# A change to a kernel

A Trainium2 kernel in Tile for eight cores. Each change is traced through the code before it is run; then its result is given, and at the end why.

## The reference

~~~python
import math
import jax, jax.numpy as jnp
from jax import lax
import numpy as np
D_MODEL = 1024
BATCH = 1
SEQ = 512
DEPTH = 2
N_META = 16
N_A = DEPTH // 2
N_B = DEPTH - N_A
N_HEADS = 8
HEAD_DIM = D_MODEL // N_HEADS
D_FF = 2816
CONV_WIDTH = 3
BLOCK = 128
PAD = (-N_META) % BLOCK
LN_EPS = 1e-5
DEEPNORM_ALPHA = (2 * DEPTH) ** 0.25
DEEPNORM_BETA = (8 * DEPTH) ** -0.25
NEG_INF = -1e30
kernel_name = "yoco_shortconv_fox_macaron_deepnorm"
def layer_norm(x, g, b):
    xf = x.astype(jnp.float32)
    mu = jnp.mean(xf, axis=-1, keepdims=True)
    var = jnp.mean(jnp.square(xf - mu), axis=-1, keepdims=True)
    y = (xf - mu) * lax.rsqrt(var + LN_EPS) * g.astype(jnp.float32) + b.astype(jnp.float32)
    return y.astype(x.dtype)
def swiglu(x, wg, wu, wd):
    return (jax.nn.silu(x @ wg) * (x @ wu)) @ wd
def short_conv(x, w_in, w_conv, w_out):
    bgate, cgate, val = jnp.split(x @ w_in, 3, axis=-1)
    u = cgate * val
    y = lax.conv_general_dilated(
        u, w_conv[:, None, :].astype(u.dtype),
        window_strides=(1,), padding=[(CONV_WIDTH - 1, 0)],
        dimension_numbers=("NWC", "WIO", "NWC"),
        feature_group_count=D_MODEL)
    return (bgate * y) @ w_out
def shared_kv(h, kv_w, f_bias):
    bsz, L, _ = h.shape
    kvf = h @ kv_w
    k = kvf[..., :D_MODEL].reshape(bsz, L, N_HEADS, HEAD_DIM)
    v = kvf[..., D_MODEL:2 * D_MODEL].reshape(bsz, L, N_HEADS, HEAD_DIM)
    f_logit = (kvf[..., 2 * D_MODEL:] + f_bias).astype(jnp.float32)
    log_f = jax.nn.log_sigmoid(f_logit)
    pad4 = ((0, 0), (PAD, 0), (0, 0), (0, 0))
    k = jnp.pad(k, pad4).transpose(0, 2, 1, 3)
    v = jnp.pad(v, pad4).transpose(0, 2, 1, 3)
    log_f = jnp.pad(log_f, ((0, 0), (PAD, 0), (0, 0)))
    c = jnp.cumsum(log_f, axis=1).transpose(0, 2, 1)
    return k, v, c
def forgetting_attention(h, w_q, w_o, k, v, c):
    bsz, L, _ = h.shape
    Lp = L + PAD
    n_blocks = Lp // BLOCK
    scale = 1.0 / math.sqrt(HEAD_DIM)
    q = (h @ w_q).reshape(bsz, L, N_HEADS, HEAD_DIM)
    q = jnp.pad(q, ((0, 0), (PAD, 0), (0, 0), (0, 0))).transpose(0, 2, 1, 3)
    k_pos = jnp.arange(Lp)
    def one_block(i):
        start = i * BLOCK
        qb = lax.dynamic_slice_in_dim(q, start, BLOCK, axis=2)
        cq = lax.dynamic_slice_in_dim(c, start, BLOCK, axis=2)
        s = jnp.einsum("bhqd,bhkd->bhqk", qb, k).astype(jnp.float32) * scale
        s = s + cq[..., :, None] - c[..., None, :]
        q_pos = start + jnp.arange(BLOCK)
        mask = (k_pos[None, :] <= q_pos[:, None]) & (k_pos[None, :] >= PAD)
        s = jnp.where(mask, s, NEG_INF)
        p = jax.nn.softmax(s, axis=-1)
        return jnp.einsum("bhqk,bhkd->bhqd", p.astype(v.dtype), v)
    o = lax.map(one_block, jnp.arange(n_blocks))
    o = o.transpose(1, 0, 3, 2, 4).reshape(bsz, Lp, D_MODEL)[:, PAD:]
    return o @ w_o
def setup_float32(seed: int = 0) -> dict:
    key = jax.random.key(0)
    ks = jax.random.split(key, 20)
    f32 = jnp.float32
    def nrm(k, shape, scale):
        return jax.random.normal(k, shape, f32) * scale
    d_s = D_MODEL ** -0.5
    f_s = D_FF ** -0.5
    x = nrm(ks[0], (BATCH, SEQ, D_MODEL), 1.0)
    meta = nrm(ks[1], (N_META, D_MODEL), 1.0)
    ffn1_wg = nrm(ks[2], (DEPTH, D_MODEL, D_FF), d_s)
    ffn1_wu = nrm(ks[3], (DEPTH, D_MODEL, D_FF), d_s)
    ffn1_wd = nrm(ks[4], (DEPTH, D_FF, D_MODEL), f_s * DEEPNORM_BETA)
    ffn2_wg = nrm(ks[5], (DEPTH, D_MODEL, D_FF), d_s)
    ffn2_wu = nrm(ks[6], (DEPTH, D_MODEL, D_FF), d_s)
    ffn2_wd = nrm(ks[7], (DEPTH, D_FF, D_MODEL), f_s * DEEPNORM_BETA)
    ln_gain = 1.0 + nrm(ks[8], (DEPTH, 3, D_MODEL), 0.02)
    ln_bias = nrm(ks[9], (DEPTH, 3, D_MODEL), 0.02)
    conv_w_in = nrm(ks[10], (N_A, D_MODEL, 3 * D_MODEL), d_s)
    conv_w = nrm(ks[11], (N_A, CONV_WIDTH, D_MODEL), CONV_WIDTH ** -0.5)
    conv_w_out = nrm(ks[12], (N_A, D_MODEL, D_MODEL), d_s * DEEPNORM_BETA)
    w_k = nrm(ks[13], (D_MODEL, D_MODEL), d_s)
    w_v = nrm(ks[14], (D_MODEL, D_MODEL), d_s * DEEPNORM_BETA)
    w_f = nrm(ks[15], (D_MODEL, N_HEADS), d_s * 0.5)
    kv_w = jnp.concatenate([w_k, w_v, w_f], axis=1)
    f_bias = 3.0 + nrm(ks[16], (N_HEADS,), 0.5)
    attn_w_q = nrm(ks[17], (N_B, D_MODEL, D_MODEL), d_s)
    attn_w_o = nrm(ks[18], (N_B, D_MODEL, D_MODEL), d_s * DEEPNORM_BETA)
    return {"x": x, "meta": meta,
            "ffn1_wg": ffn1_wg, "ffn1_wu": ffn1_wu, "ffn1_wd": ffn1_wd,
            "ffn2_wg": ffn2_wg, "ffn2_wu": ffn2_wu, "ffn2_wd": ffn2_wd,
            "ln_gain": ln_gain, "ln_bias": ln_bias,
            "conv_w_in": conv_w_in, "conv_w": conv_w, "conv_w_out": conv_w_out,
            "kv_w": kv_w, "f_bias": f_bias,
            "attn_w_q": attn_w_q, "attn_w_o": attn_w_o}
def reference_float32(x, meta, ffn1_wg, ffn1_wu, ffn1_wd, ffn2_wg, ffn2_wu, ffn2_wd,
              ln_gain, ln_bias, conv_w_in, conv_w, conv_w_out, kv_w, f_bias,
              attn_w_q, attn_w_o):
    bsz = x.shape[0]
    h = jnp.concatenate(
        [jnp.broadcast_to(meta.astype(x.dtype)[None], (bsz, N_META, D_MODEL)), x], axis=1)
    k_sh = v_sh = c_sh = None
    for l in range(DEPTH):
        h = layer_norm(DEEPNORM_ALPHA * h + 0.5 * swiglu(h, ffn1_wg[l], ffn1_wu[l], ffn1_wd[l]),
                       ln_gain[l, 0], ln_bias[l, 0])
        if l < N_A:
            mix = short_conv(h, conv_w_in[l], conv_w[l], conv_w_out[l])
        else:
            j = l - N_A
            mix = forgetting_attention(h, attn_w_q[j], attn_w_o[j], k_sh, v_sh, c_sh)
        h = layer_norm(DEEPNORM_ALPHA * h + mix, ln_gain[l, 1], ln_bias[l, 1])
        h = layer_norm(DEEPNORM_ALPHA * h + 0.5 * swiglu(h, ffn2_wg[l], ffn2_wu[l], ffn2_wd[l]),
                       ln_gain[l, 2], ln_bias[l, 2])
        if l == N_A - 1:
            k_sh, v_sh, c_sh = shared_kv(h, kv_w, f_bias)
    return h[:, N_META:]
_drawn_inputs = setup_float32
def setup_float32(seed=0):
    import zlib
    import numpy as np
    out = dict(_drawn_inputs(seed))
    spreads = {}
    factors = {'meta': 10.935, 'f_bias': 26.624, 'attn_w_q': 2.986}
    for name, (base, spread) in spreads.items():
        noise = np.random.default_rng([zlib.crc32(name.encode()), seed]).standard_normal(out[name].shape)
        drawn = base * np.exp(spread * noise) if base else spread * noise
        out[name] = __import__('jax').numpy.asarray(drawn.astype(out[name].dtype))
    for name, factor in factors.items():
        out[name] = (out[name] * factor).astype(out[name].dtype)
    return out
def setup_inputs():
    return {k: jnp.asarray(v).astype(jnp.bfloat16) for k, v in setup_float32(0).items()}
def reference(**inputs):
    out = reference_float32(**{k: v.astype(jnp.float32) for k, v in inputs.items()})
    return jax.tree.map(lambda v: v.astype(jnp.bfloat16), out)
~~~

## The kernel

This version passes the check below. Parts that the changes do not touch are left out, as marked.

~~~python
from concourse import mybir
import concourse.bass as bass
from concourse.masks import make_identity, make_causal_mask
CORES = ("core_a", "core_b", "hbm")
def input_shard_spec():
    return {
        "ffn1_wg": (None, None, CORES),
        "ffn1_wu": (None, None, CORES),
        "ffn1_wd": (None, CORES, None),
        "ffn2_wg": (None, None, CORES),
        "ffn2_wu": (None, None, CORES),
        "ffn2_wd": (None, CORES, None),
        "conv_w": (None, None, CORES),
        "conv_w_out": (None, CORES, None),
        "attn_w_q": (None, None, CORES),
        "attn_w_o": (None, CORES, None),
        "f_bias": (CORES,),
    }
GROUPS = [list(range(8))]
ALPHA = 4.0 ** 0.25
EPS = 1e-5
FT = ((0, 128), (128, 128), (256, 96))
SEED = -1.8343391965361263e-20
C3, CA, CB, CC = -0.31380043, 2.525840348338506, -1.675495131029699, 2.764005295886142
DG = ((0, 3), (3, 6), (6, 8))
NCH = 4
T0 = (0, 144, 272, 400)
NS = (144, 128, 128, 128)
NT0 = (18, 16, 16, 16, 8)
LAST = ((0, 0, 16), (1, 0, 16), (2, 0, 16), (3, 0, 8), (3, 8, 8))
KT = [(0, 16), (16, 144), (144, 272), (272, 400), (400, 528)]
BANKS = {"mm": 4, "ln": 1, "tr": 2, "wm": 1}
LOAD_START = 15.0
LOAD_DUTY = 0.42
WARM = 0.8
LNMM = False
NSEMS = 12
KSPLIT = (0,)
def PS(li, c):
    return int(li < 5 or c < 3)
def SW(li, c):
    return c > 0 if li < 3 else li == 3 or c < 3
def DSPLIT(li, c):
    return False
def RS(li, c):
    return False
def PR(li, c):
    return -ORDER[li, c]
ORDER = {(li, c): li * 4 + c for li in (0, 1, 2, 2.6, 3, 4, 5) for c in range(5)}
ORDER.update({(6 + li, c): li * 4 + c for li in range(6) for c in range(5)})
class Plan:
    COLL = (0.65, 0.35)
    def __init__(self):
        self.ops = []
        self.last_w = {}
        self.readers = {}
        self.cur = 0
    def bank(self, kind):
        return {"kind": kind, "ops": [], "tile": None}
    def op(self, eng, dur, fn, r=(), w=(), b=(), prio=None, table=None, release=0.0, kind=None):
        i = len(self.ops)
        deps = set()
        for k in r:
            deps |= self.last_w.get(k, set())
            self.readers.setdefault(k, set()).add(i)
        for k in w:
            deps |= self.last_w.get(k, set()) | self.readers.get(k, set())
            self.last_w[k] = {i}
            self.readers[k] = set()
        deps.discard(i)
        for x in b:
            x["ops"].append(i)
        engs = (eng,) if isinstance(eng, str) else eng
        self.ops.append(dict(i=i, engs=engs, dur=dur, fn=fn, deps=deps, b=b, prio=self.cur if prio is None else prio, table=table, release=release, kind=kind, w=list(w)))
        return i
# ... lines 76 to 110 left out
        def alloc_at(o):
            t = 0.0
            for x in o["b"]:
                if "slot" not in x:
                    f = [s for s in slots[x["kind"]] if s is not None]
                    if not f:
                        return None
                    t = max(t, min(f))
            return t
# ... lines 120 to 163 left out
        return sorted(range(n), key=lambda i: (start[i], i))
def kernel(tc, ins, outs):
# ... lines 166 to 169 left out
    A = mybir.ActivationFunctionType
    Op = mybir.AluOpType
    X = mybir.AxisListType.X
    V = nc.vector
    S = nc.scalar
    G = nc.gpsimd
# ... lines 176 to 178 left out
        def matmul(self, *a, **k):
            self.last = nc.tensor.matmul(*a, **k)
        def transpose(self, *a, **k):
            self.last = nc.tensor.transpose(*a, **k)
    T = PE()
    SYNC = mybir.DependencyInfo(mybir.DependencyClass.Sync, mybir.DependencyReason.DATA)
    RSQ = (
# ... lines 186 to 191 left out
    P = Plan()
    op = P.op
    def mmt(n, cols):
        return n * max(0.027, cols * 0.000514)
    def ev(cols, rate=0.96):
        return {"ACT": 0.06 + cols / 1200, "DVE": 0.065 + cols / rate / 1000}
    def vt_(cols, rate=0.96):
        return 0.065 + cols / rate / 1000
    with (
        tc.tile_pool(name="w", bufs=1) as wp,
        tc.tile_pool(name="act", bufs=1) as ap,
        tc.tile_pool(name="ps", bufs=1, space=bass.MemoryType.PSUM) as pp,
    ):
        made = {}
        def at(shape, dt, name):
            if name not in made:
                made[name] = ap.tile(shape, dt, name=name)
            return made[name]
        banks = {k: [pp.tile([128, 8, 128], bf, name=f"tr{i}") if k == "tr" else pp.tile([128, 512], f32, name=f"{k}{i}") for i in range(c)]
                 for k, c in BANKS.items()}
        def B(x):
            return banks[x["kind"]][x["slot"]]
        pid = nc.sync.partition_id()
        pidg = nc.gpsimd.partition_id()
        def evac(dst, src, eng):
            if eng == "ACT":
                S.copy(dst, src)
            else:
                V.tensor_copy(dst, src)
        EV = ("ACT", "DVE")
        load_clock = [0.0]
        def load(key, us, dst, src, late=True):
            rel = 1.2
            if late:
                rel = LOAD_START + load_clock[0] / LOAD_DUTY
                load_clock[0] += us
            i = op("DMA", us, lambda e: nc.sync.dma_start(out=dst(), in_=src()), w=[key], kind="load", release=rel)
            P.ops[i]["prio"] = -100 - i / 1000
            P.ops[i]["late"] = late
        xs = wp.tile([128, 4, 1024], bf, name="xs")
        xm = wp.tile([16, 1024], bf, name="xm")
        lnp_raw = wp.tile([48, 2, 128], bf, name="lnp_raw")
        cw_raw = wp.tile([128, 3], bf, name="cw_raw")
        fb_raw = wp.tile([128, 1], bf, name="fb_raw")
        W = {}
        def load_w(name, l, cols, late=True, key=None):
            t = wp.tile([128, 8, cols], bf, name=f"{name}_{l}")
            src = lambda: ins[name][l].rearrange("(k p) f -> p k f", p=128)
            n = (4 if late else 2) if cols > 128 else 1
            for a in range(n):
                ks = slice(a * 8 // n, (a + 1) * 8 // n)
                load((name, l, a), cols * 8 / 1310 / n, lambda ks=ks: t[:, ks], lambda ks=ks: src()[:, ks], late)
            return t, [(name, l, a) for a in range(n)]
        def load_wd(name, l, late=True):
            t = wp.tile([128, 3, 1024], bf, name=f"{name}_{l}")
            if not late:
                load((name, l, 0), 1.58, lambda: t[:, 0:2], lambda: ins[name][l, 0:256].rearrange("(k p) d -> p k d", p=128), late)
                load((name, l, 1), 0.6, lambda: t[0:96, 2], lambda: ins[name][l, 256:352], late)
                return t, [(name, l, 0), (name, l, 1)]
            for k, (f0, fn) in enumerate(FT):
                load((name, l, k), 0.6 if k == 2 else 0.79, lambda k=k, fn=fn: t[0:fn, k], lambda f0=f0, fn=fn: ins[name][l, f0:f0 + fn])
            return t, [(name, l, k) for k in range(3)]
        def load_cols(name, src, offs, tot):
            t = wp.tile([128, 8, tot], bf, name=name)
            b = 0
            for i, (o, n) in enumerate(offs):
                load((name, i), 1.46 if n > 1 else 0.45, lambda b=b, n=n: t[:, :, b:b + n],
                     lambda o=o, n=n: src.rearrange("(k p) c -> p k c", p=128)[:, :, bass.ds(pid * n + o, n)])
                b += n
            return t, [(name, i) for i in range(len(offs))]
        def load_row(name):
            t = wp.tile([128, 1024], bf, name="r_" + name)
            load((name, 0), 0.8, lambda: t[:], lambda: ins[name][0])
            return t, [(name, 0)]
        def xload(c):
            load(("xs", c), 0.78, lambda: xs[:, c], lambda: ins["x"][0, c * 128:(c + 1) * 128], False)
        load(("xm",), 0.09, lambda: xm[:], lambda: ins["meta"][:, :], False)
        xload(0)
        W["g", 0, 1] = load_w("ffn1_wg", 0, 352, False)
        xload(1)
        W["u", 0, 1] = load_w("ffn1_wu", 0, 352, False)
        load(("lnp0",), 0.07, lambda: lnp_raw[:, 0], lambda: ins["ln_gain"][:, :, :].rearrange("l s (k p) -> (l s k) p", p=128), False)
        load(("lnp1",), 0.07, lambda: lnp_raw[:, 1], lambda: ins["ln_bias"][:, :, :].rearrange("l s (k p) -> (l s k) p", p=128), False)
        xload(2)
        W["d", 0, 1] = load_wd("ffn1_wd", 0, False)
        xload(3)
        load(("cw_raw",), 0.17, lambda: cw_raw[:], lambda: ins["conv_w"][0].rearrange("j c -> c j"), False)
        load(("fb_raw",), 0.06, lambda: fb_raw[:], lambda: ins["f_bias"][None, :].to_broadcast([128, 1]), False)
        wcin, wcin_k = load_cols("wcin", ins["conv_w_in"][0], ((1024, 128), (2048, 128), (0, 128)), 384)
        wcout, wcout_k = load_row("conv_w_out")
        for s in ("g", "u"):
            W[s, 0, 2] = load_w("ffn2_w" + s, 0, 352)
        W["d", 0, 2] = load_wd("ffn2_wd", 0)
        wkv, wkv_k = load_cols("wkv", ins["kv_w"], ((0, 128), (1024, 128), (2048, 1)), 257)
        for s in ("g", "u"):
            W[s, 1, 1] = load_w("ffn1_w" + s, 1, 352)
# ... lines 288 to 293 left out
        ident = wp.tile([128, 128], bf, name="ident")
        make_identity(nc, ident[:])
        onesd = wp.tile([128, 128], bf, name="onesd")
        V.memset(onesd[:], 1.0 / 1024)
        gexp = wp.tile([128, 2, 48, 18], bf, name="gexp")
        cdiag = wp.tile([128, 3, 128], bf, name="cdiag")
        cmask = wp.tile([128, 128], bf, name="cmask")
        utri = wp.tile([128, 128], f32, name="utri")
        onesf = wp.tile([128, 128], f32, name="onesf")
        ones3 = wp.tile([3, 128], bf, name="ones3")
        fg = wp.tile([128, 6, 5], f32, name="fg")
        pre = wp.tile([128, 6], f32, name="pre")
        fc = wp.tile([128, 5, 3], bf, name="fc")
        fb = wp.tile([128, 1], f32, name="fb")
        ubuf = wp.tile([128, 2 + 528], bf, name="ubuf")
        lng = wp.tile([128, 2, 48], bf, name="lng")
        cw = wp.tile([128, 3], f32, name="cw")
        s5 = wp.tile([1, 1], bf, name="s5")
        kT = wp.tile([128, 528], bf, name="kT")
        vt = wp.tile([128, 5, 128], bf, name="vt")
        ct = wp.tile([3, 528], bf, name="ct")
        op("ACT", 0.06, lambda e: S.activation(s5[0:1, 0:1], ident[0:1, 0:1], A.Silu), w=["s5"], table=("silu",))
        wb = P.bank("mm")
        for _ in range(14):
            op("PE", 0.215, lambda e: [T.matmul(B(wb)[:, 0:128], lhsT=onesd[:], rhs=onesd[:], start=True, stop=True) for _ in range(2)], b=[wb], release=0.8, prio=-200)
        def setup():
            x = P.bank("tr")
            def tr(e):
                for j in range(2):
                    T.transpose(B(x)[:, j, 0:48], lnp_raw[:, j], ident[0:48, 0:48])
            op("PE", 0.15, tr, r=[("lnp0",), ("lnp1",)], w=["lngp"], b=[x])
            op("DVE", 0.2, lambda e: V.tensor_copy(lng[:], B(x)[:, 0:2, 0:48]), r=["lngp"], w=["lng"], b=[x])
            for li in range(6):
# ... lines 327 to 332 left out
                    def cd(e):
                        G.memset(ubuf[:, 0:2], 0.0)
                        for j in range(3):
                            G.tensor_scalar(out=cdiag[:, j], in0=ident[:], scalar1=cw[:, j:j + 1], scalar2=None, op0=Op.mult)
                    op("POOL", 1.0, cd, r=["cw"], w=["cdiag"])
            def rest(e):
                make_causal_mask(nc, cmask[:], -1e30)
                G.memset(onesf[:], 1.0)
                G.memset(utri[:], 1.0)
                G.affine_select(out=utri[:], in_=utri[:], compare_op=Op.is_ge, fill=0.0, base=0, pattern=[[1, 128]], channel_multiplier=-1)
                G.memset(ones3[:], 1.0)
                G.memset(fg[:, 0], 1e30)
                G.memset(pre[:, 0:1], 0.0)
                G.tensor_copy(fb[:], fb_raw[:])
            op("POOL", 4.0, rest, r=[("fb_raw",)], w=["consts"])
        def transpose_in(c, dst, parts):
            for src, key, lo, n in parts:
                for a in (0, 4):
                    x = P.bank("tr")
                    def tr(e, src=src, n=n, x=x, a=a):
                        for k in range(4):
                            T.transpose(B(x)[:, k, 0:n], src[:, (a + k) * 128:(a + k + 1) * 128], ident[0:n, 0:n])
                    op("PE", 0.27 if n > 16 else 0.11, tr, r=[key], w=[("trx", c, a, lo)], b=[x])
                    op(EV, ev(4 * n, 1.6), lambda e, a=a, lo=lo, n=n, x=x: evac(dst[:, a:a + 4, lo:lo + n], B(x)[:, 0:4, 0:n], e),
                       r=[("trx", c, a, lo)], w=[("h", c, a, lo)], b=[x])
        class Rows:
            def __init__(self, tile, flat, keys, lo=0):
                self.tile, self.flat, self.lo, self.keys = tile, flat, lo, keys
            def rhs(self, k):
                return self.tile[:, k, self.lo:] if self.flat else self.tile[:, :, k, :]
        def mm8(x, lo, n, lhs, h, rows=128, ks=range(8), first=True):
            def f(e):
                for k in ks:
                    T.matmul(B(x)[0:rows, lo:lo + n], lhsT=lhs(k), rhs=h.rhs(k), start=(k == 0 and first), stop=(k == 7), skip_group_check=len(ks) < 8)
            return f
        def down(c, li, wfn, wk, rhs, rk, ks, N, nt):
            part = at([128, 64 * NT0[c]], bf, f"part{c}")[:, 0:64 * nt].rearrange("p (s k t) -> p s k t", s=8, k=8)
            for gi, (d0, d1) in enumerate(DG):
                x = P.bank("mm")
                def mm(e, d0=d0, d1=d1, x=x, ks=ks, first=True):
                    for d in range(d0, d1):
                        for i, (k, kn) in enumerate(ks):
                            T.matmul(B(x)[:, (d - d0) * N:(d - d0 + 1) * N], lhsT=wfn(k, kn, d), rhs=rhs[0:kn, k], start=(first and d == d0 and i == 0), stop=(k == last), skip_group_check=True)
                m = d1 - d0
                last = ks[-1][0]
                if len(ks) == 3 and DSPLIT(li, c):
                    op("PE", mmt(m * 2, N), lambda e, mm=mm: mm(e, ks=ks[0:2]), r=wk + rk[0:1], w=[("dm", c, gi)], b=[x])
                    op("PE", mmt(m, N), lambda e, mm=mm: mm(e, ks=ks[2:3], first=False), r=wk + rk[1:2] + [("dm", c, gi)], w=[("dn", c, gi)], b=[x])
                else:
                    op("PE", mmt(m * len(ks), N), mm, r=wk + rk, w=[("dn", c, gi)], b=[x])
                op(EV, ev((d1 - d0) * N), lambda e, d0=d0, d1=d1, x=x: evac(
                    part[:, :, d0:d1].rearrange("p s d t -> p d s t"),
                    B(x)[:, 0:(d1 - d0) * N].rearrange("p (d s t) -> p d s t", s=8, t=nt), e),
                    r=[("dn", c, gi)], w=[("part", c, gi)], b=[x])
            return part
        def third(c, l, wg, wu, wk, h, act, x):
            f0, fn = FT[2]
            def mm(e):
                for k in range(8):
                    for j, w in enumerate((wg, wu)):
                        T.matmul(B(x)[:, j * fn:(j + 1) * fn], lhsT=h.rhs(k), rhs=w[:, k, f0:f0 + fn], start=(k == 0 and j == 0), stop=(k == 7), skip_group_check=True)
            op("PE", mmt(16, fn), mm, r=wk + h.keys, w=[("p2", c)], b=[x])
            sg = at([128, fn], bf, f"sgt{c}")
            at_ = at([128, fn], bf, f"actt{c}")
            gp, up = (lambda: B(x)[:, 0:fn]), (lambda: B(x)[:, fn:2 * fn])
            if l == 0:
                op("ACT", 0.06 + fn / 1200, lambda e: S.activation(sg[:], gp(), A.Silu), r=[("p2", c)], w=[("sgt", c)], b=[x], table=("silu",))
            else:
                th = at([128, fn], f32, f"tht{c % 2}")
                op("ACT", 0.06 + fn / 1200, lambda e: S.activation(th[:], gp(), A.Tanh, scale=0.5), r=[("p2", c)], w=[("tht", c % 2)], b=[x], table=("silu", "exp"))
                op("DVE", vt_(fn), lambda e: V.scalar_tensor_tensor(out=sg[:], in0=th[:], scalar=1.0, in1=gp(), op0=Op.add, op1=Op.mult),
                   r=[("p2", c), ("tht", c % 2)], w=[("sgt", c)], b=[x])
            op("DVE", vt_(fn), lambda e: V.scalar_tensor_tensor(out=at_[:], in0=sg[:], scalar=0.5 if l == 0 else 0.25, in1=up(), op0=Op.mult, op1=Op.mult),
               r=[("p2", c), ("sgt", c)], w=[("actt", c)], b=[x])
            t = P.bank("tr")
            op("PE", 0.066, lambda e: T.transpose(B(t)[0:fn, 0], at_[:], ident[:]), r=[("actt", c)], w=[("act2", c)], b=[t])
            op(EV, ev(128, 1.6), lambda e: evac(act[0:fn, 2], B(t)[0:fn, 0], e), r=[("act2", c)], w=[("act", c, 1)], b=[t])
        def ffn(c, li, l, s, h, N, nt):
            P.cur = PR(li, c)
# ... lines 412 to 414 left out
            th = at([128, 3, N], f32, f"th{c % 2}_{N}") if l == 1 else None
            xg, xu, x2 = P.bank("mm"), P.bank("mm"), P.bank("mm")
            place = {("g", 0): (xg, 0), ("g", 1): (xg, N), ("u", 0): (xu, 0), ("u", 1): (xu, N), ("g", 2): (x2, 0), ("u", 2): (x2, N)}
            swap = SW(li, c)
            for nm, i in (("g", 0), ("g", 1), ("u", 0), ("u", 1), ("g", 2), ("u", 2))[0:4 if swap else 6]:
                w, wk = (wg, wgk) if nm == "g" else (wu, wuk)
                f0, fn = FT[i]
                x, lo = place[nm, i]
                lhs = lambda k, w=w, f0=f0, fn=fn: w[:, k, f0:f0 + fn]
                if li or c not in KSPLIT:
                    op("PE", mmt(8, N), mm8(x, lo, N, lhs, h, fn), r=wk + h.keys, w=[("p" + nm, c, i)], b=[x])
                    continue
                for a in range(2):
                    first = lo == 0
                    r = [("q" + nm, c, i)] if a else [] if first else [("qg", c, i - 1 if i < 2 else i)] if nm == "g" or i == 2 else [("qu", c, 0)]
                    op("PE", mmt(4, N), mm8(x, lo, N, lhs, h, fn, range(4 * a, 4 * a + 4), first), r=[wk[a]] + [y for y in h.keys if y[2] == 4 * a] + r,
                       w=[("p" + nm if a else "q" + nm, c, i)], b=[x])
            if swap:
                third(c, l, wg, wu, wgk + wuk, h, act, x2)
            for pi, (p, a, b) in enumerate(((128, 0, 2), (96, 2, 3))[0:1 if swap else 2]):
                cols = (b - a) * N
                fl = lambda t, p=p, a=a, b=b: t[0:p, a:b].rearrange("p a n -> p (a n)")
                for nm in "gu":
                    x, lo = place[nm, a]
                    pk = [("p" + nm, c, i) for i in range(a, b)]
                    src = lambda x=x, p=p, lo=lo, cols=cols: B(x)[0:p, lo:lo + cols]
                    if nm == "u":
                        op("DVE", vt_(cols), lambda e, src=src, fl=fl: V.scalar_tensor_tensor(
                            out=fl(act), in0=fl(sg), scalar=0.5 if l == 0 else 0.25, in1=src(), op0=Op.mult, op1=Op.mult),
                            r=pk + [("sg", c, pi)], w=[("act", c, pi)], b=[x])
                    elif l == 0:
                        op("ACT", 0.06 + cols / 1200, lambda e, src=src, fl=fl: S.activation(fl(sg), src(), A.Silu),
                           r=pk, w=[("sg", c, pi)], b=[x], table=("silu",))
                    else:
                        op("ACT", 0.06 + cols / 1200, lambda e, src=src, fl=fl: S.activation(fl(th), src(), A.Tanh, scale=0.5),
                           r=pk, w=[("th", c % 2, pi)], b=[x], table=("silu", "exp"))
                        op("DVE", vt_(cols), lambda e, src=src, fl=fl: V.scalar_tensor_tensor(
                            out=fl(sg), in0=fl(th), scalar=1.0, in1=src(), op0=Op.add, op1=Op.mult),
                            r=pk + [("th", c % 2, pi)], w=[("sg", c, pi)], b=[x])
            return down(c, li, lambda k, kn, d: wd[0:kn, k, d * 128:(d + 1) * 128], wdk, act, [("act", c, 0), ("act", c, 1)],
                        [(i, fn) for i, (_, fn) in enumerate(FT)], N, nt)
        def exchange(c, nt, dst, src, r, w, tile, part=None, **pat):
            sem = sems[2 * c + ("repeat" in pat)]
            rs = "reduce" in pat
            def go(e):
                inc = cc.remote_dma_broadcast_einops(dst(), src(), remote_sem=sem, **pat)
                cc.wait_inc(sem, inc, acquire=[tile[:]], acquire_for_writing=[part] if rs else [])
            if not rs:
# ... lines 463 to 466 left out
            def tell(e):
                inc = cc.remote_dma_broadcast_einops(word[:], part[0:16, 0, :, 0], remote_sem=told, repeat="R p f -> S p R f")
                cc.wait_inc(told, inc, acquire=[word[:], part])
            op("DMA", 0.05, tell, r=r, w=[("word", c)], kind="coll")
            op("NET", 0.05, go, r=r + [("word", c)], w=w + r, kind="rs")
        def reduce_ln(c, li, part, nt, hres, hk, final=False):
# ... lines 473 to 475 left out
            y = yy[:, :, 0]
            x = P.bank("mm" if LNMM or (li == 5 and c >= 3) else "ln")
            pk = [("part", c, g) for g in range(3)]
            if RS(li, c):
                recv = RSUM[c]
                exchange(c, nt, lambda: recv[:, 0:n], lambda: part.rearrange("p s k t -> p (s k t)"), pk, [("rsum", c)], recv, part,
                         reduce="R p (S f) -> S p f", op=Op.add)
                op("DVE", vt_(n), lambda e: V.scalar_tensor_tensor(
                    out=y, in0=hres, scalar=ALPHA, in1=recv[:, 0:n].rearrange("p (k t) -> p k t", k=8), op0=Op.mult, op1=Op.add),
                   r=[("rsum", c), hk], w=[("y", c)])
            else:
                recv = RECV[c]
                exchange(c, nt, lambda: recv[:, :, 0:n], lambda: part.rearrange("p s k t -> p s (k t)"), pk, [("recv", c)], recv,
                         rearrange="R p S f -> S p R f")
                m = 8
                for _ in range(PS(li, c)):
                    m //= 2
                    op("DVE", vt_(m * n, 1.92), lambda e, m=m: V.tensor_tensor(out=recv[:, 0:m, 0:n], in0=recv[:, 0:m, 0:n], in1=recv[:, m:2 * m, 0:n], op=Op.add),
                       r=[("recv", c)], w=[("recv", c)])
                def sm8(e):
                    for r in range(m):
                        T.matmul(B(x)[:, 0:n], lhsT=ident[:], rhs=recv[:, r, 0:n], start=(r == 0), stop=(r == m - 1))
                op("PE", mmt(m, n), sm8, r=[("recv", c)], w=[("sum", c)], b=[x])
                op("DVE", vt_(n), lambda e: V.scalar_tensor_tensor(
                    out=y, in0=hres, scalar=ALPHA, in1=B(x)[:, 0:n].rearrange("p (k t) -> p k t", k=8), op0=Op.mult, op1=Op.add),
                   r=[("sum", c), hk], w=[("y", c)], b=[x])
            def sq(e):
                if e == "ACT":
                    S.activation(yy[:, :, 1], y, A.Square)
                else:
                    V.tensor_tensor(out=yy[:, :, 1], in0=y, in1=y, op=Op.mult)
            op(("DVE", "ACT"), vt_(n, 1.9), sq, r=[("y", c)], w=[("y2", c)])
            st = lambda a, b: B(x)[:, 160 + a * nt:160 + b * nt]
            def stats(e):
                for k in range(8):
                    T.matmul(st(0, 2), lhsT=onesd[:], rhs=yy[:, k].rearrange("p a t -> p (a t)"), start=(k == 0), stop=(k == 7))
            op("PE", mmt(8, 2 * nt), stats, r=[("y", c), ("y2", c)], w=[("st", c)], b=[x])
            sm = at([128, 8, nt], f32, f"sm{c}_{nt}")
            bc = lambda a: a.unsqueeze(1).to_broadcast([128, 8, nt])
            z = at([128, 2, 8, nt], bf, f"z{c}_{nt}")
            gk = lambda j: gexp[:, j, li * 8:(li + 1) * 8, 0:nt]
            K = lambda *a: [("lnk", c) + (i,) for i in a]
            op("ACT", 0.07, lambda e: S.activation(sm[:, 0], st(0, 1), A.Square), r=[("st", c)], w=K("m2"), b=[x])
            op("DVE", 0.09, lambda e: V.scalar_tensor_tensor(out=sm[:, 1], in0=st(1, 2), scalar=EPS, in1=sm[:, 0], op0=Op.add, op1=Op.subtract),
               r=[("st", c)] + K("m2"), w=K("v"), b=[x])
            op("DVE", vt_(n), lambda e: V.tensor_tensor(out=z[:, 0], in0=y, in1=bc(st(0, 1)), op=Op.subtract), r=[("st", c), ("y", c)], w=K("z0"), b=[x])
            op("DVE", 0.085, lambda e: V.tensor_scalar(out=sm[:, 2].bitcast(i32), in0=sm[:, 1].bitcast(i32), scalar1=1, scalar2=-1,
                                                      op0=Op.logical_shift_right, op1=Op.bitwise_xor), r=K("v"), w=K("r"))
            op("DVE", vt_(n, 1.9), lambda e: V.tensor_tensor(out=z[:, 1], in0=z[:, 0], in1=gk(0), op=Op.mult), r=K("z0") + [("gexp", 0, li)], w=K("z1"))
            for o_, a, sc, b, p0, p1, rr, ww in RSQ:
                op("DVE", 0.09, lambda e, o_=o_, a=a, sc=sc, b=b, p0=p0, p1=p1: V.scalar_tensor_tensor(
                    out=sm[:, o_], in0=sm[:, a], scalar=sc, in1=sm[:, b], op0=p0, op1=p1), r=K(*rr), w=K(ww))
            zr = at([128, 8, nt], bf, f"zr{c}_{nt}")
            op("DVE", vt_(n), lambda e: V.scalar_tensor_tensor(out=zr[:], in0=bc(sm[:, 5]), scalar=SEED * C3, in1=z[:, 1], op0=Op.mult, op1=Op.mult),
               r=K("rs", "z1"), w=K("zr"))
            if not final:
                hs = at([128, 8, nt], bf, f"hs{c}_{li % 2}_{nt}")
                op("DVE", vt_(n, 1.9), lambda e: V.tensor_tensor(out=hs[:], in0=zr[:], in1=gk(1), op=Op.add),
                   r=K("zr") + [("gexp", 1, li)], w=[("hs", c, li % 2)])
                return hs
            o = at([128, nt, 4, 2], bf, f"of{c}")
            op("DVE", vt_(n), lambda e: V.tensor_tensor(out=o[:].rearrange("p t k j -> p (k j) t"), in0=zr[:], in1=gk(1), op=Op.add),
               r=K("zr") + [("gexp", 1, li)], w=[("o", c)])
            return o
        def gather(c, li, hs, nt, flat=False):
            if flat:
                hT = HFLAT[c]
                dst, pat = hT[:, :, 0:8 * nt].rearrange("p k (r t) -> p k r t", r=8), "R p k t -> S p k R t"
                key = ("hF", c)
            else:
                hT = HT[c, li % 2]
                dst, pat = hT[:, :, :, 0:nt], "R p k t -> S p R k t"
                key = ("hT", c, li % 2)
            exchange(c, nt, lambda: dst, lambda: hs[:], [("hs", c, li % 2)], [key], hT, repeat=pat)
            return Rows(hT[:, :, 0:8 * nt] if flat else hT if nt == NT0[c] else hT[:, :, :, 0:nt], flat, [key])
        def conv(c, li, h, N, nt):
            P.cur = PR(li, c)
            t0 = T0[c]
            sb = at([128, 2, N], bf, f"cv{c}")
            xs_ = [P.bank("mm") for _ in range(3)]
            for j in range(3):
                op("PE", mmt(8, N), mm8(xs_[j], 0, N, lambda k, j=j: wcin[:, k, j * 128:(j + 1) * 128], h), r=[wcin_k[j]] + h.keys, w=[("cp", c, j)], b=[xs_[j]])
                if j == 1:
                    op("DVE", vt_(N), lambda e: V.tensor_tensor(out=ubuf[:, 2 + t0:2 + t0 + N], in0=sb[:, 0], in1=B(xs_[1])[:, 0:N], op=Op.mult),
                       r=[("cs", c, 0), ("cp", c, 1)], w=[("ub", c)], b=[xs_[1]])
                else:
                    op(EV, ev(N), lambda e, j=j: evac(sb[:, j // 2], B(xs_[j])[:, 0:N], e), r=[("cp", c, j)], w=[("cs", c, j // 2)], b=[xs_[j]])
            x = P.bank("mm")
            def taps(e):
                for j in range(3):
                    T.matmul(B(x)[:, 0:N], lhsT=cdiag[:, j], rhs=ubuf[:, t0 + j:t0 + j + N], start=(j == 0), stop=(j == 2))
            op("PE", mmt(3, N), taps, r=["cdiag", ("ub", c)] + ([("ub", c - 1)] if c else []), w=[("cy", c)], b=[x])
            zc = at([128, 1, N], bf, f"zc{c}")
            op("DVE", vt_(N), lambda e: V.tensor_tensor(out=zc[:, 0], in0=sb[:, 1], in1=B(x)[:, 0:N], op=Op.mult), r=[("cs", c, 1), ("cy", c)], w=[("zc", c)], b=[x])
            return down(c, li, lambda k, kn, d: wcout[:, d * 128:(d + 1) * 128], wcout_k, zc, [("zc", c)], [(0, 128)], N, nt)
        def kv(c, h, N):
            P.cur = PR(2.6, c)
            x = P.bank("mm")
            op("PE", mmt(8, N), mm8(x, 0, N, lambda k: wkv[:, k, 0:128], h), r=[wkv_k[0]] + h.keys, w=[("pk", c)], b=[x])
            op(EV, ev(N), lambda e: evac(kT[:, T0[c]:T0[c] + N], B(x)[:, 0:N], e), r=[("pk", c)], w=[("kT", c)], b=[x])
            tiles = [(0, 0, 16), (1, 16, 144)] if c == 0 else [(c + 1, 0, 128)]
            for j, a, b in tiles:
                y = P.bank("mm")
                def mm(e, a=a, b=b, y=y):
                    for k in range(8):
                        T.matmul(B(y)[0:b - a, 0:129], lhsT=h.tile[:, k, a:b], rhs=wkv[:, k, 128:257], start=(k == 0), stop=(k == 7))
                op("PE", mmt(8, 129), mm, r=wkv_k[1:] + h.keys, w=[("pv", j)], b=[y])
                op("DVE", 0.07, lambda e, a=a, b=b, j=j, y=y: V.tensor_scalar(
                    out=fg[0:b - a, 0, j:j + 1], in0=B(y)[0:b - a, 128:129], scalar1=fb[0:b - a, 0:1], scalar2=None, op0=Op.add),
                   r=[("pv", j), "consts"], w=[("fcol", j)], b=[y])
                op(EV, ev(128), lambda e, a=a, b=b, j=j, y=y: evac(vt[0:b - a, j], B(y)[0:b - a, 0:128], e), r=[("pv", j)], w=[("vt", j)], b=[y])
        def forget(j0, j1):
            n = j1 - j0
            t = fg[:, :, j0:j1]
            x, y = P.bank("mm"), P.bank("tr")
            F = lambda *a: [("f", i, j0) for i in a]
            op("DVE", 0.08, lambda e: V.scalar_tensor_tensor(out=t[:, 1], in0=t[:, 0], scalar=-1.0, in1=t[:, 0], op0=Op.mult, op1=Op.max),
               r=[("fcol", j) for j in range(j0, j1)], w=F(1))
            op("ACT", 0.1, lambda e: S.activation(t[:, 2], t[:, 1], A.Exp, scale=-1.0), r=F(1), w=F(2), table=("exp",))
            def y0(e):
                V.tensor_scalar(out=t[:, 3], in0=t[:, 2], scalar1=-0.306852819, scalar2=1.0, op0=Op.mult, op1=Op.add)
                V.tensor_tensor(out=t[:, 3], in0=t[:, 3], in1=t[:, 2], op=Op.mult)
            op("DVE", 0.3, y0, r=F(2), w=F(3))
            op("ACT", 0.1, lambda e: S.activation(t[:, 1], t[:, 3], A.Exp), r=F(3), w=F(1, 8), table=("exp",))
            def halley(e):
                V.scalar_tensor_tensor(out=t[:, 4], in0=t[:, 2], scalar=1.0, in1=t[:, 1], op0=Op.add, op1=Op.subtract)
                V.scalar_tensor_tensor(out=t[:, 5], in0=t[:, 2], scalar=1.0, in1=t[:, 1], op0=Op.add, op1=Op.add)
                V.reciprocal(t[:, 5], t[:, 5])
                V.scalar_tensor_tensor(out=t[:, 3], in0=t[:, 0], scalar=0.0, in1=t[:, 3], op0=Op.min, op1=Op.subtract)
                V.scalar_tensor_tensor(out=t[:, 4], in0=t[:, 4], scalar=-2.0, in1=t[:, 5], op0=Op.mult, op1=Op.mult)
                V.tensor_tensor(out=t[:, 4], in0=t[:, 4], in1=t[:, 3], op=Op.add)
            op("DVE", 1.1, halley, r=F(2, 3, 8), w=F(4))
            op("DVE", 0.08, lambda e: V.tensor_tensor_scan(out=pre[:, j0 + 1:j1 + 1], data0=onesf[:, 0:n], data1=t[:, 4], initial=pre[:, j0:j0 + 1], op0=Op.mult, op1=Op.add),
               r=F(4) + ["consts", ("pre", j0)], w=[("pre", j1)])
            def cum(e):
                T.matmul(B(x)[:, j0:j1], lhsT=utri[:], rhs=t[:, 4], start=True, stop=False)
                T.matmul(B(x)[:, j0:j1], lhsT=onesf[:], rhs=pre[:, j0:j1], start=False, stop=True)
            op("PE", 0.5, cum, r=["consts", ("pre", j1)] + F(4), w=F(5), b=[x])
            def chain(e):
                ps = B(x)[:, j0:j1]
                V.tensor_scalar(out=fc[:, j0:j1, 0], in0=ps, scalar1=-1.0, scalar2=None, op0=Op.mult)
                V.scalar_tensor_tensor(out=t[:, 5], in0=ps, scalar=-1.0, in1=fc[:, j0:j1, 0], op0=Op.mult, op1=Op.subtract)
                V.tensor_copy(fc[:, j0:j1, 1], t[:, 5])
                V.tensor_tensor(out=fc[:, j0:j1, 2], in0=t[:, 5], in1=fc[:, j0:j1, 1], op=Op.subtract)
            op("DVE", 0.8, chain, r=F(5), w=F(6), b=[x])
            def tr(e):
                for j in range(j0, j1):
                    T.transpose(B(y)[0:3, j - j0], fc[:, j], ident[:])
            op("PE", 0.07 * n, tr, r=F(6), w=F(7), b=[y])
            def out_(e):
                a = j0
                if j0 == 0:
                    V.tensor_copy(ct[:, 0:16], B(y)[0:3, 0, 0:16])
                    a = 1
                V.tensor_copy(ct[:, KT[a][0]:KT[j1 - 1][1]].rearrange("p (j t) -> p j t", t=128), B(y)[0:3, a - j0:n])
            op("DVE", vt_(128 * n) + (0.08 if j0 == 0 else 0), out_, r=F(7), w=[("ct", j) for j in range(j0, j1)], b=[y])
        def attn(c, li, h, nt):
            P.cur = PR(li, c)
            N = 128
# ... lines 635 to 644 left out
            for gi, js in enumerate(groups):
                sc = P.bank("mm")
                lo, hi = KT[js[0]][0], KT[js[-1]][1]
                def score(e, sc=sc, lo=lo, hi=hi, js=js):
                    T.matmul(B(sc)[:, 0:hi - lo], lhsT=qT[:], rhs=kT[:, lo:hi], start=True, stop=False, skip_group_check=True)
                    T.matmul(B(sc)[:, 0:hi - lo], lhsT=ones3[:], rhs=ct[:, lo:hi], start=False, stop=js[-1] != nj - 1, skip_group_check=True)
                    if js[-1] == nj - 1:
                        T.matmul(B(sc)[:, hi - lo - 128:hi - lo], lhsT=ident[:], rhs=cmask[:], start=False, stop=True, skip_group_check=True)
                op("PE", mmt(1, 2 * (hi - lo)) + 0.27, score, r=[("qT", c), "consts"] + [("ct", j) for j in js] + [("kT", max(0, j - 1)) for j in js], w=[("sc", c, gi)], b=[sc])
                op("DVE", vt_(hi - lo), lambda e, sc=sc, lo=lo, hi=hi, gi=gi: V.tensor_reduce(
                    out=sm[:, gi:gi + 1], in_=B(sc)[:, 0:hi - lo], axis=X, op=Op.max, negate=True), r=[("sc", c, gi)], w=[("mx", c, gi)], b=[sc])
# ... lines 656 to 659 left out
                op("DVE", 0.07, lambda e: V.tensor_tensor(out=sm[:, 2:3], in0=sm[:, 0:1], in1=sm[:, 1:2], op=Op.min), r=[("mx", c, 0), ("mx", c, 1)], w=[("mx", c, 2)])
# ... lines 661 to 666 left out
            def norm(e):
                if two:
                    V.tensor_tensor(out=sm[:, 5:6], in0=sm[:, 3:4], in1=sm[:, 4:5], op=Op.add)
                V.reciprocal(sm[:, 6:7], sm[:, 5:6] if two else sm[:, 3:4])
                V.tensor_scalar(out=p[:, 0:nk], in0=p[:, 0:nk], scalar1=sm[:, 6:7], scalar2=None, op0=Op.mult)
            op("DVE", 0.75 if two else 0.5, norm, r=pk, w=[("pn", c)])
            t = P.bank("tr")
            pT = at([128, 5, 128], bf, f"pT{c}")
            def tr(e):
                for j in range(nj):
                    a, b = KT[j]
                    T.transpose(B(t)[0:b - a, j], p[:, a:b], ident[:])
            op("PE", mmt(nj, 128) + 0.2, tr, r=[("pn", c)], w=[("pt", c)], b=[t])
            op("ACT", 0.17, lambda e: S.copy(pT[0:16, 0], B(t)[0:16, 0]), r=[("pt", c)], w=[("pT", c, 0)], b=[t])
            op("DVE", vt_(128 * (nj - 1)), lambda e: V.tensor_copy(pT[:, 1:nj], B(t)[:, 1:nj]), r=[("pt", c)], w=[("pT", c, 1)], b=[t])
            po = P.bank("mm")
            def pv(e):
                for j in range(nj):
                    kn = KT[j][1] - KT[j][0]
                    T.matmul(B(po)[:, 0:128], lhsT=vt[0:kn, j], rhs=pT[0:kn, j], start=(j == 0), stop=(j == nj - 1))
# ... lines 687 to 690 left out
        def emit(p, o, c, t0, nt):
            t = P.bank("tr")
            m = 4 * nt
            def tr(e):
                for j in range(2):
                    T.transpose(B(t)[0:m, j], o[:, :, :, j].rearrange("p t k -> p (t k)"), ident[:])
# ... lines 697 to 704 left out
        CS = range(NCH)
        RECV = [wp.tile([128, 8, 8 * nt], bf, name=f"recv{c}") for c, nt in enumerate(NT0)]
        HT = {(c, li % 2): wp.tile([128, 8, 8, NT0[c]], bf, name=f"hT{c}_{li}") for c in CS for li in (0, 3)}
        HFLAT = [wp.tile([128, 8, NS[c]], bf, name=f"hF{c}") for c in CS]
        OD = [W["g", 0, 1][0], W["u", 0, 1][0], W["g", 0, 2][0], W["u", 0, 2][0], W["g", 1, 1][0]]
        RSUM = [wp.tile([128, 8 * NT0[c]], bf, name=f"rsum{c}") for c in CS]
# ... lines 711 to 713 left out
        FLAGS = [wp.tile([16, 8, 8], bf, name=f"word{c}") for c in CS]
        shared = [t[:] for t in OD + RECV + RSUM + FLAGS + list(HT.values()) + HFLAT]
        parts_ = [at([128, 64 * NT0[c]], bf, f"part{c}")[:] for c in range(5)]
        with tc.collective(replica_groups=GROUPS, shared_outs=shared, shared_ins=parts_, sems=NSEMS) as cc:
# ... lines 718 to 780 left out
            ET = mybir.EngineType
            with tc.manual_schedule(engines={ET.PE, ET.DVE, ET.Activation, ET.SP}):
                for _, i in posts:
# ... lines 784 to 787 left out
                    if o.get("late") and T.last is not None:
                        tc.add_manual_dep(r.ins, T.last.ins.name, SYNC, reason="weights stay out of the way of exchanges")
~~~

## The check

Each version is built for the chip and then run in the instruction-level simulator with its race detector on. The run must end, and the outputs must be finite and agree with the reference within bounds. A version can fail by a data race, a semaphore race, a deadlock, NaN or inf, wrong values, a read of memory that it has not written, or a refusal by the build. The simulator fills memory that was never written with NaN and refuses most reads of bytes that still belong to an earlier tile. Tile gives a tile its slot at its first write; tiles of one tag take their slots in the order in which the code first writes them, while other ready work may be reordered; a deadlock over slots is found when the kernel is built.

## Change 1, to the kernel above

~~~diff
--- before.py
+++ after.py
@@ -237,7 +237,7 @@
         def load_w(name, l, cols, late=True, key=None):
             t = wp.tile([128, 8, cols], bf, name=f"{name}_{l}")
             src = lambda: ins[name][l].rearrange("(k p) f -> p k f", p=128)
-            n = (4 if late else 2) if cols > 128 else 1
+            n = 4 if cols > 128 else 1
             for a in range(n):
                 ks = slice(a * 8 // n, (a + 1) * 8 // n)
                 load((name, l, a), cols * 8 / 1310 / n, lambda ks=ks: t[:, ks], lambda ks=ks: src()[:, ks], late)
@@ -255,17 +255,22 @@
             t = wp.tile([128, 8, tot], bf, name=name)
             b = 0
             for i, (o, n) in enumerate(offs):
-                load((name, i), 1.46 if n > 1 else 0.45, lambda b=b, n=n: t[:, :, b:b + n],
-                     lambda o=o, n=n: src.rearrange("(k p) c -> p k c", p=128)[:, :, bass.ds(pid * n + o, n)])
+                m = 2 if n > 1 else 1
+                for a in range(m):
+                    ks = slice(a * 8 // m, (a + 1) * 8 // m)
+                    load((name, i, a), 0.73 if n > 1 else 0.45, lambda b=b, n=n, ks=ks: t[:, ks, b:b + n],
+                         lambda o=o, n=n, ks=ks: src.rearrange("(k p) c -> p k c", p=128)[:, ks, bass.ds(pid * n + o, n)])
                 b += n
-            return t, [(name, i) for i in range(len(offs))]
+            return t, [[(name, i, a) for a in range(2 if n > 1 else 1)] for i, (_, n) in enumerate(offs)]
         def load_row(name):
             t = wp.tile([128, 1024], bf, name="r_" + name)
             load((name, 0), 0.8, lambda: t[:], lambda: ins[name][0])
             return t, [(name, 0)]
         def xload(c):
-            load(("xs", c), 0.78, lambda: xs[:, c], lambda: ins["x"][0, c * 128:(c + 1) * 128], False)
-        load(("xm",), 0.09, lambda: xm[:], lambda: ins["meta"][:, :], False)
+            for a in (0, 4):
+                d = slice(a * 128, (a + 4) * 128)
+                load(("xs", c, a), 0.39, lambda: xs[:, c, d], lambda: ins["x"][0, c * 128:(c + 1) * 128, d], False)
+        load(("xm", 0), 0.09, lambda: xm[:], lambda: ins["meta"][:, :], False)
         xload(0)
         W["g", 0, 1] = load_w("ffn1_wg", 0, 352, False)
         xload(1)
@@ -352,7 +357,7 @@
                     def tr(e, src=src, n=n, x=x, a=a):
                         for k in range(4):
                             T.transpose(B(x)[:, k, 0:n], src[:, (a + k) * 128:(a + k + 1) * 128], ident[0:n, 0:n])
-                    op("PE", 0.27 if n > 16 else 0.11, tr, r=[key], w=[("trx", c, a, lo)], b=[x])
+                    op("PE", 0.27 if n > 16 else 0.11, tr, r=[key + ((0,) if n == 16 else (a,))], w=[("trx", c, a, lo)], b=[x])
                     op(EV, ev(4 * n, 1.6), lambda e, a=a, lo=lo, n=n, x=x: evac(dst[:, a:a + 4, lo:lo + n], B(x)[:, 0:4, 0:n], e),
                        r=[("trx", c, a, lo)], w=[("h", c, a, lo)], b=[x])
         class Rows:
@@ -424,11 +429,11 @@
                 if li or c not in KSPLIT:
                     op("PE", mmt(8, N), mm8(x, lo, N, lhs, h, fn), r=wk + h.keys, w=[("p" + nm, c, i)], b=[x])
                     continue
-                for a in range(2):
+                for a in range(4):
                     first = lo == 0
-                    r = [("q" + nm, c, i)] if a else [] if first else [("qg", c, i - 1 if i < 2 else i)] if nm == "g" or i == 2 else [("qu", c, 0)]
-                    op("PE", mmt(4, N), mm8(x, lo, N, lhs, h, fn, range(4 * a, 4 * a + 4), first), r=[wk[a]] + [y for y in h.keys if y[2] == 4 * a] + r,
-                       w=[("p" + nm if a else "q" + nm, c, i)], b=[x])
+                    r = [("q" + nm, c, i, a - 1)] if a else [] if first else [("qg", c, i - 1 if i < 2 else i, 0)] if nm == "g" or i == 2 else [("qu", c, 0, 0)]
+                    op("PE", mmt(2, N), mm8(x, lo, N, lhs, h, fn, range(2 * a, 2 * a + 2), first), r=[wk[a]] + [y for y in h.keys if y[2] == a // 2 * 4] + r,
+                       w=[("q" + nm, c, i, a) if a < 3 else ("p" + nm, c, i)], b=[x])
             if swap:
                 third(c, l, wg, wu, wgk + wuk, h, act, x2)
             for pi, (p, a, b) in enumerate(((128, 0, 2), (96, 2, 3))[0:1 if swap else 2]):
@@ -504,7 +509,7 @@
                     S.activation(yy[:, :, 1], y, A.Square)
                 else:
                     V.tensor_tensor(out=yy[:, :, 1], in0=y, in1=y, op=Op.mult)
-            op(("DVE", "ACT"), vt_(n, 1.9), sq, r=[("y", c)], w=[("y2", c)])
+            op(("DVE", "ACT"), {"DVE": vt_(n, 1.9), "ACT": 0.075 + n / 1000}, sq, r=[("y", c)], w=[("y2", c)])
             st = lambda a, b: B(x)[:, 160 + a * nt:160 + b * nt]
             def stats(e):
                 for k in range(8):
@@ -554,7 +559,7 @@
             sb = at([128, 2, N], bf, f"cv{c}")
             xs_ = [P.bank("mm") for _ in range(3)]
             for j in range(3):
-                op("PE", mmt(8, N), mm8(xs_[j], 0, N, lambda k, j=j: wcin[:, k, j * 128:(j + 1) * 128], h), r=[wcin_k[j]] + h.keys, w=[("cp", c, j)], b=[xs_[j]])
+                op("PE", mmt(8, N), mm8(xs_[j], 0, N, lambda k, j=j: wcin[:, k, j * 128:(j + 1) * 128], h), r=wcin_k[j] + h.keys, w=[("cp", c, j)], b=[xs_[j]])
                 if j == 1:
                     op("DVE", vt_(N), lambda e: V.tensor_tensor(out=ubuf[:, 2 + t0:2 + t0 + N], in0=sb[:, 0], in1=B(xs_[1])[:, 0:N], op=Op.mult),
                        r=[("cs", c, 0), ("cp", c, 1)], w=[("ub", c)], b=[xs_[1]])
@@ -571,7 +576,7 @@
         def kv(c, h, N):
             P.cur = PR(2.6, c)
             x = P.bank("mm")
-            op("PE", mmt(8, N), mm8(x, 0, N, lambda k: wkv[:, k, 0:128], h), r=[wkv_k[0]] + h.keys, w=[("pk", c)], b=[x])
+            op("PE", mmt(8, N), mm8(x, 0, N, lambda k: wkv[:, k, 0:128], h), r=wkv_k[0] + h.keys, w=[("pk", c)], b=[x])
             op(EV, ev(N), lambda e: evac(kT[:, T0[c]:T0[c] + N], B(x)[:, 0:N], e), r=[("pk", c)], w=[("kT", c)], b=[x])
             tiles = [(0, 0, 16), (1, 16, 144)] if c == 0 else [(c + 1, 0, 128)]
             for j, a, b in tiles:
@@ -579,7 +584,7 @@
                 def mm(e, a=a, b=b, y=y):
                     for k in range(8):
                         T.matmul(B(y)[0:b - a, 0:129], lhsT=h.tile[:, k, a:b], rhs=wkv[:, k, 128:257], start=(k == 0), stop=(k == 7))
-                op("PE", mmt(8, 129), mm, r=wkv_k[1:] + h.keys, w=[("pv", j)], b=[y])
+                op("PE", mmt(8, 129), mm, r=wkv_k[1] + wkv_k[2] + h.keys, w=[("pv", j)], b=[y])
                 op("DVE", 0.07, lambda e, a=a, b=b, j=j, y=y: V.tensor_scalar(
                     out=fg[0:b - a, 0, j:j + 1], in0=B(y)[0:b - a, 128:129], scalar1=fb[0:b - a, 0:1], scalar2=None, op0=Op.add),
                    r=[("pv", j), "consts"], w=[("fcol", j)], b=[y])
~~~

### Trace

1. The hunks, in order.
 - `load_w`: early weights go from 2 to 4 pieces over k; keys `(name, l, 0..3)`.
 - `load_cols`: each 128-column piece of `wcin`/`wkv` is split into two halves of k; keys `(name, i, a)`; the function now returns a list of lists.
 - `xload`: each `xs[:, c]` load becomes two loads of 512 columns, with keys `("xs", c, 0)` and `("xs", c, 4)`. `xm` gets key `("xm", 0)`.
 - `transpose_in`: the PE reads the half key instead of the whole key.
 - `ffn`: the split of the first layer's gate/up matmuls goes from 2 parts to 4, in the same "mm" banks.
 - `reduce_ln`: the duration estimate of `sq` becomes a dict per engine.
 - `conv`, `kv`: read lists are adapted to the list of lists.

2. `load_w`. For early weights n = 4, so `ks = slice(a * 8 // 4, (a + 1) * 8 // 4)`. The trips give 0:2, 2:4, 4:6, 6:8, which together cover k = 0..7. The lambdas are `lambda ks=ks: t[:, ks]` and `lambda ks=ks: src()[:, ks]`. Each piece keeps its own slice, because the default argument is evaluated when the lambda is made. This matters since `load` stores `lambda e: nc.sync.dma_start(out=dst(), in_=src())`, which runs later. The returned keys are the four written ones. Closed by `ks=ks`.

3. `load_cols`. For n = 128, m = 2, with slices 0:4 and 4:8. For n = 1, m = 1, with slice 0:8. The destination lambda binds `b=b, n=n, ks=ks` and the source lambda binds `o=o, n=n, ks=ks`. `b += n` stands outside the inner loop, so both halves land at the same columns: 0, 128, 256 for `wcin` and 0, 128, 256 for `wkv`. Returned for `wkv`: two keys, two keys, one key. `kv` reads `wkv_k[0]`, then `wkv_k[1] + wkv_k[2]`, which are three keys covering columns 128:257. `conv` reads `wcin_k[j]`, two keys. All written names are matched by read names.

4. `xload`. The lines are:
 `for a in (0, 4):`
 `d = slice(a * 128, (a + 4) * 128)`
 `load(("xs", c, a), 0.39, lambda: xs[:, c, d], lambda: ins["x"][0, c * 128:(c + 1) * 128, d], False)`.
 Question: which `d` does each lambda see when it runs? Neither lambda takes `d` as a default argument, unlike those in steps 2 and 3. `d` is a local variable of `xload`, shared by both lambdas as one closure cell.

5. When do they run? `load` calls `op("DMA", us, lambda e: nc.sync.dma_start(out=dst(), in_=src()), ...)`, and `Plan.op` only stores `fn=fn` in a dict. The emission happens in the loop `for _, i in posts:` under `tc.manual_schedule`, long after `xload` returned. PSUM tiles prove the deferral as well: `B(x)` uses `x["slot"]`, which the scheduler assigns after the ops are recorded.

6. By hand for `xload(0)`. Trip a = 0: d = slice(0, 512), and load `("xs", 0, 0)` is recorded. Trip a = 4: d is rebound to slice(512, 1024), and load `("xs", 0, 4)` is recorded. On return the cell holds slice(512, 1024). At emission both DMAs are `xs[:, 0, 512:1024] <- x[0, 0:128, 512:1024]`. `c` is a parameter, one per call, so `xload(1)`, `xload(2)` and `xload(3)` go to their own c with the same defect. Columns 0:512 of every `xs[:, c]` are written by nobody: `xs` is made by `wp.tile([128, 4, 1024], bf, name="xs")`, and no other printed line fills it.

7. Who reads those columns? `transpose_in` with a = 0 runs, for k = 0..3, `T.transpose(B(x)[:, k, 0:n], src[:, (a + k) * 128:(a + k + 1) * 128], ident[0:n, 0:n])`, that is columns 0:128, 128:256, 256:384 and 384:512 of `xs[:, c]`. Its read key `("xs", c, 0)` was recorded as written, so the plan regards it as satisfied, although the DMA under that key wrote the other half. The call sites of `transpose_in` are not printed, but `xs` exists only to feed it. The PE therefore reads SBUF bytes never written; the fill there is NaN.

8. Do the two identical DMAs race? They write the same bytes with equal values under different keys. The plan does not order them, but Tile tracks writes to a tile by its accesses and inserts semaphores for write after write. This is not a stronger fault than step 7.

9. `transpose_in` keys: `key + ((0,) if n == 16 else (a,))`. `("xm",)` becomes `("xm", 0)` for both a, matching the single load of all 1024 columns. `("xs", c)` becomes `("xs", c, 0)` or `("xs", c, 4)`. The names match the recorded writes.

10. `ffn` split, c = 0, li = 0. For ("g", 0), lo = 0: a = 0 has r = [] and uses ks 0:2, starting with `start=(k == 0 and first)`. Then a = 1 reads `("qg", 0, 0, 0)`, a = 2 reads `("qg", 0, 0, 1)`, and a = 3 reads `("qg", 0, 0, 2)`, writes `("pg", 0, 0)` and stops at k = 7. For ("g", 1), lo = N: a = 0 reads `("qg", 0, 0, 0)`, so the bank-clearing start comes first. ("u", 1) waits on `("qu", 0, 0, 0)`, and ("u", 2) on `("qg", 0, 2, 0)`. The Trainium skill's PSUM page says a starting matmul clears the written-bits of the whole bank in its quadrants, and one without it overwrites where they are clear. Here only the lo = 0 group starts, and it precedes the others. For ("g", 2) and ("u", 2) both groups use 96 rows, the same quadrants. `wk[a]` covers k 2a:2a+2, and `y[2] == a // 2 * 4` gives 0, 0, 4, 4. Sound.

11. `reduce_ln`: the dict has the same form as `ev(...)`, used with an engine tuple, so `schedule` already meets such durations (its body is partly left out). `sq` itself is unchanged. Harmless.

12. Weighing. The only fault is the late-bound `d` in `xload`, and it is certain on every schedule. Half of each x tile is never loaded, and the first transposes of `xs` columns 0:512 read never-written memory. NaN in the result would be the consequence further on, but the unwritten read is met first. The forecast is a failure by a read of memory that was never written, with NaN as the near alternative.

Verdict before the run: it reads memory that it has not written, or goes out of bounds (chance of passing: 2 in 100).

### Result

The version produced NaN or inf.

~~~text
concourse.bass_interp.WorkerFailure: Worker process crashed during simulation: 1 (exit code 1), 2 (exit code 1), 3 (exit code 1), 4 (exit code 1), 5 (exit code 1), 6 (exit code 1), 7 (exit code 1), 8 (exit code 1)
Worker 1 raised bass_rust.NonfiniteError: tr0_108 has 65536 nan elements, 100%
(The other workers' errors are in this exception's `raised`, and on stderr.)
~~~

## Trying a fix

Steps 4 to 7 of the trace found this fault: `d` in `xload` is late-bound. The message fits it: worker 1 reports `tr0_108`, likely the first "tr" bank, as 65536 nan elements, 100%, the `transpose_in` output of unwritten `xs` columns. A repair must bind `d` per trip.

~~~diff
--- before.py
+++ after.py
@@ -270,5 +270,5 @@
             for a in (0, 4):
                 d = slice(a * 128, (a + 4) * 128)
-                load(("xs", c, a), 0.39, lambda: xs[:, c, d], lambda: ins["x"][0, c * 128:(c + 1) * 128, d], False)
+                load(("xs", c, a), 0.39, lambda d=d: xs[:, c, d], lambda d=d: ins["x"][0, c * 128:(c + 1) * 128, d], False)
         load(("xm", 0), 0.09, lambda: xm[:], lambda: ins["meta"][:, :], False)
         xload(0)
~~~

With `d=d` in both lambdas each trip keeps its own slice, so columns 0:512 and 512:1024 of every `xs[:, c]` are loaded under the key that the transposes read. No tile and no key is added. The remaining risk is a second fault hidden by the early NaN: the four-part split in `ffn`, the duration dict in `reduce_ln`, or a left-out reader of the changed keys. The split's starts precede the other groups, so a pass is likely. Chance of passing: 87 in 100.

The patched version passed the check.

The patched version passed, which confirms the late-bound `d`; it was not run on a chip. Binding `d=d` in both lambdas cures the fault and gives up nothing of the change: the half loads and the four-way split stay. The printed `name=f"tr{i}"` gives the name `tr0` to the first "tr" bank; that `transpose_in` filled it here rests on call sites that are left out. The duration dict in `reduce_ln` was not tested alone.

## Why change 1 failed

The deciding rule is the code's: a Python closure reads its variable at call time, and `load` only records its lambdas for later. Before the change there was no `d`: one load filled `xs[:, c]` whole, and `c`, a parameter, is fixed per call.

On a chip the harm would be real: half of each x row is never loaded, so the kernel would compute on leftover SBUF bytes (not run).

The trace in hindsight. The forecast was right about the cause: steps 4 to 7 found the late-bound `d`. The outcome kind in step 12, "a failure by a read of memory that was never written, with NaN as the near alternative", is false, and so is its "the unwritten read is met first": the run reported NaN in `tr0_108`.

The 65536 elements, 128 × 4 × 128, fit one four-block transpose of step 7; the count would be the same for a = 4, but only a = 0 reads unwritten columns. Step 7's call sites of `transpose_in` and its "`xs` exists only to feed it" rest on left-out lines, as does part of step 5's loop body. Step 8's automatic ordering of the duplicate DMAs was not tested on its own; the patch removes the overlap. The patched version's pass bears out the key names and the four-way split of step 10 in the simulator.

To carry over. When lambdas made in a loop are stored and called later, check that every name that the loop rebinds is bound per trip, by a default argument or as a parameter of a function called in each trip. A plan key recorded as written does not show that its bytes are written.
